# A change to a kernel

A Trainium2 kernel in raw Bass. Each change is traced through the code before it is run; then its result is given, and at the end why.

## The inputs

From the reference program:

~~~python
D_MODEL = 1024
BATCH = 1
SEQ = 2048
DEPTH = 1
GRID_W = 64
CTX_LEN = 256
N_BRANCH = 4
BR_W = D_MODEL // 4
HEAD_DIM = 64
N_HEADS = BR_W // HEAD_DIM
CHUNK = 128
NA_ROWS = 8
NA_COLS = 16
LORA_W = 64
LORA_A = 64
RW_IN = 3 * BR_W + LORA_W + LORA_A
POOL_WINDOWS = (2, 4, 8, 16)
EPS = 1e-6
GN_EPS = 64e-5
IN_COLS = 10 * BR_W + RW_IN + N_BRANCH * D_MODEL
SEGMENTS = (("gm_u", BR_W), ("gm_v", BR_W), ("gm_g", BR_W),
            ("na_q", BR_W), ("na_k", BR_W), ("na_v", BR_W), ("na_g", BR_W),
            ("rw_in", RW_IN), ("rw_g", BR_W),
            ("pl_p", BR_W), ("pl_g", BR_W),
            ("merge", N_BRANCH * D_MODEL))
kernel_name = "hybrid_gmlp_natten_rwkv7_pool_dit"
_drawn_inputs = setup_inputs
def setup_inputs(seed: int = 0) -> dict:
    key = jax.random.key(seed)
    ks = jax.random.split(key, 32)
    f32 = jnp.float32
    def nrm(k, shape, s):
        return jax.random.normal(k, shape, f32) * s
    L, D, H, N = DEPTH, D_MODEL, N_HEADS, HEAD_DIM
    return {
        "x": nrm(ks[0], (BATCH, SEQ, D), 1.0),
        "c": nrm(ks[1], (BATCH, D), 1.0),
        "ctx": nrm(ks[2], (BATCH, CTX_LEN, D), 1.0),
        "c_ctx": nrm(ks[3], (D,), 1.0),
        "ada_w": nrm(ks[4], (L, D, 3 * D), 0.5 * D ** -0.5),
        "ada_b": nrm(ks[5], (L, 3 * D), 0.02),
        "norm_g": 1.0 + nrm(ks[6], (L, D), 0.05),
        "w_in": nrm(ks[7], (L, D, IN_COLS), D ** -0.5),
        "gm_ln_g": 1.0 + nrm(ks[8], (L, H, N), 0.05),
        "gm_ln_b": nrm(ks[9], (L, H, N), 0.02),
        "gm_ws": nrm(ks[10], (L, H, CHUNK, CHUNK), CHUNK ** -0.5),
        "gm_bs": 1.0 + nrm(ks[11], (L, H, CHUNK), 0.05),
        "na_rpb": nrm(ks[12], (L, H, 2 * NA_ROWS - 1, 2 * NA_COLS - 1), 0.1),
        "rw_mu": jax.random.uniform(ks[13], (L, RW_IN), f32, 0.0, 1.0),
        "rw_w0": jax.random.uniform(ks[14], (L, 2, BR_W), f32, -6.0, -1.0),
        "rw_w2": nrm(ks[15], (L, 2, LORA_W, BR_W), 0.1),
        "rw_a0": nrm(ks[16], (L, 2, BR_W), 0.1),
        "rw_a2": nrm(ks[17], (L, 2, LORA_A, BR_W), 0.1),
        "rw_kk": 0.85 + nrm(ks[18], (L, BR_W), 0.05),
        "rw_ka": 1.0 + nrm(ks[19], (L, BR_W), 0.05),
        "rw_rk": nrm(ks[20], (L, H, N), 0.1),
        "rw_gn_g": 1.0 + nrm(ks[21], (L, BR_W), 0.05),
        "rw_gn_b": nrm(ks[22], (L, BR_W), 0.02),
        "pl_w": nrm(ks[23], (L, H, N, N), N ** -0.5),
        "pl_scale": 1.0 + nrm(ks[24], (L, BR_W), 0.1),
        "w_br": nrm(ks[25], (L, N_BRANCH, BR_W, D), BR_W ** -0.5),
        "w_out": nrm(ks[26], (L, D, D), D ** -0.5),
        "final_g": 1.0 + nrm(ks[27], (D,), 0.05),
    }
def setup_inputs(seed=0):
    import zlib
    import numpy as np
    out = dict(_drawn_inputs(seed))
    spreads = {}
    factors = {'ctx': 3.475,
     'c_ctx': 2.74,
     'ada_b': 3.502,
     'norm_g': 3.258,
     'gm_ln_g': 22.473,
     'gm_ln_b': 50.59,
     'gm_bs': 21.47,
     'na_rpb': 200.0,
     'rw_w2': 6.31,
     'rw_a0': 8.0,
     'rw_kk': 199.707,
     'rw_ka': 4.63,
     'rw_gn_g': 51.897,
     'rw_gn_b': 200.0,
     'pl_scale': 16.559}
    for name, (base, spread) in spreads.items():
        noise = np.random.default_rng([zlib.crc32(name.encode()), seed]).standard_normal(out[name].shape)
        drawn = base * np.exp(spread * noise) if base else spread * noise
        out[name] = __import__('jax').numpy.asarray(drawn.astype(out[name].dtype))
    for name, factor in factors.items():
        out[name] = (out[name] * factor).astype(out[name].dtype)
    return out
~~~

## The kernel

This version passes the check below. Parts that the changes do not touch are left out, as marked.

~~~python
import numpy as np
import concourse.bass as bass
from concourse import mybir
from contextlib import ExitStack
F32 = mybir.dt.float32
F32R = mybir.dt.float32r
ALU = mybir.AluOpType
ACT = mybir.ActivationFunctionType
AX = mybir.AxisListType
P = 128
D = 1024
KT = D // P
CTX = 256
SEQ = 2048
NT = CTX + SEQ
BLK = 512
NB = SEQ // BLK
BR = 256
CH = 64
# ... lines 20 to 22 left out
Z_CTX, Z_LAT = 1, CTX + 2
GRID = 64
NDR = 15
T_GU, T_GV, T_GG, T_Q, T_K, T_V, T_NG, T_RW, T_RG, T_PP, T_PG, T_END = 0, 2, 4, 6, 8, 10, 12, 14, 21, 23, 25, 27
# ... lines 27 to 31 left out
        self.sem = ctx.enter_context(nc.semaphore(name))
# ... lines 33 to 41 left out
def front_stage(nc, t, s):
# ... lines 43 to 51 left out
    with ExitStack() as ctx:
        sb = lambda name, shape, dt=F32: ctx.enter_context(nc.sbuf_tensor(name, shape, dt))
        sem = lambda name: ctx.enter_context(nc.semaphore(name))
        with ExitStack() as early:
            ada = early.enter_context(nc.sbuf_tensor("ada", [P, KT, 2 * D], F32))
            x0 = early.enter_context(nc.sbuf_tensor("x_rows_first", [P, 8, D], F32))
        hh, hl = sb("h_hi", [P, 7, 4, BLK], F32R), sb("h_lo", [P, 7, 4, BLK], F32R)
        wh, wl = sb("w_hi", [P, 7, 4, P], F32R), sb("w_lo", [P, 7, 4, P], F32R)
        raw = sb("w_raw", [P, 4, 4, P])
        zs = sb("z_slots", [P, 4, BLK])
        with ExitStack() as early:
            st = early.enter_context(nc.sbuf_tensor("h_stage", [P, KT, HALF], F32))
# ... lines 64 to 70 left out
        late, t2 = xr[:, 2, :], xr[:, 2:4, :].rearrange("p a (b t) -> p (a b) t", t=BLK)
        rows = zs[:, 1, :]
        ps = ctx.enter_context(nc.psum_tensor("proj_ps", [P, 8, BLK], F32))
# ... lines 74 to 86 left out
        w_sum, w_hi, w_lo, p_done = sem("w_sums"), sem("w_hi_ready"), sem("w_lo_ready"), sem("products_done")
# ... lines 88 to 92 left out
        V, A, T, G = nc.vector, nc.scalar, nc.tensor, nc.gpsimd
# ... lines 94 to 221 left out
        def _(act):
# ... lines 223 to 241 left out
            def modulate_first(j):
                for k in range(4, 8):
                    cols = st[:, k, j * BLK:(j + 1) * BLK]
# ... lines 245 to 263 left out
            def gates(turn):
                for q, n in ((Z11, 3), (Z22, 5), (Z21, 6), (Z12, 7)):
                    act.wait_ge(ev, turn * 7 + n)
                    A.activation(zs[:, q, :], zs[:, q, :], ACT.Sigmoid).then_inc(gated, 1)
# ... lines 268 to 273 left out
            A.activation(s["mod"][:, 1, 2 * KT:3 * KT], cc[:, 0, :], ACT.Silu).then_inc(silu_c, 1)
# ... lines 275 to 370 left out
        def _(dve):
# ... lines 372 to 381 left out
            def modulate_first(j):
                for k in range(4):
                    cols = st[:, k, j * BLK:(j + 1) * BLK]
# ... lines 385 to 401 left out
            def split_w(turn, i):
                dve.wait_ge(w_hi, turn * 7 + (i + 1))
                V.tensor_tensor(wl[:, i, :, :], raw[:, W_SOURCE[i], :, :], wh[:, i, :, :].bitcast(F32), ALU.subtract).then_inc(w_lo, 1)
# ... lines 405 to 616 left out
        def _(pe):
# ... lines 618 to 628 left out
            def product(turn, i, fresh=None, c=None):
                pe.wait_ge(w_lo, turn * 7 + (i + 1))
# ... lines 631 to 656 left out
            def single(half):
                turn = half * NTURN + SINGLE
                pe.wait_ge(w_lo, turn * 7 + 7)
# ... lines 660 to 706 left out
        self.sem = ctx.enter_context(nc.semaphore(name))
# ... lines 708 to 715 left out
    def after(self, eng, turn, result):
        eng.wait_ge(self.sem, turn * self.each + self.at[result])
# ... lines 718 to 727 left out
def recurrence_local_stage(nc, t, s, chain):
    with ExitStack() as ctx:
        sb = lambda name, shape, dt=F32: ctx.enter_context(nc.sbuf_tensor(name, shape, dt))
        sem = lambda name: ctx.enter_context(nc.semaphore(name))
# ... lines 732 to 759 left out
        ps = ctx.enter_context(nc.psum_tensor("rw_ps", [P, 8, BLK], F32))
# ... lines 761 to 787 left out
        def units(eng, prologue, unit):
# ... lines 789 to 797 left out
        def _(sp):
            def load(n):
# ... lines 800 to 803 left out
                sp.dma_start(zin[:], t["zT"][T_RW:T_RG, :, bass.ds(c0, RB + 2)].rearrange("k p t -> p k t")).then_inc(z_in, 16)
# ... lines 805 to 815 left out
            def turn(n, more):
                for d in range(2):
# ... lines 818 to 824 left out
                    if d == 0:
                        prep_v.after(sp, n, "bonus")
                        sp.dma_start(t["bonusT"][:, :, bass.ds(n * RB, RB)].rearrange("m p t -> p m t"), bst[:]).then_inc(b_stored, 16)
# ... lines 828 to 886 left out
        V, A, T = nc.vector, nc.scalar, nc.tensor
# ... lines 888 to 1143 left out
        def _(pe):
# ... lines 1145 to 1196 left out
            def unit(n, d, nxt):
# ... lines 1198 to 1328 left out
                for g in range(2):
                    for m in range(2):
                        at = g * 256 + m * CH
                        for part in range(3):
                            for q in range(2):
                                for c in range(2):
                                    ch = slice(m * P + q * CH, m * P + (q + 1) * CH)
                                    bh = Bt[half(c), g, ch]
                                    o_p, o_q = (ps[half(q), c, at + i * P:at + i * P + CH] for i in range(2))
# ... lines 1338 to 1348 left out
LATE = 4 * NC_ALL * CH
L_G, L_K, L_Q, L_V = 0, 0, NT, NT + SEQ
L_OUT = L_V + NT
L_BONUS, L_RG, L_BIAS, L_PROBS = L_OUT + BLK, L_OUT + 2 * BLK, L_OUT + 3 * BLK, L_OUT
L_W, L_ROWS = ((0, 2 * D), (0, 4 * D), (0, 6 * D), (1, 4 * D)), 2 * D
L_X, L_FG, L_BHI = 6 * D, 8 * D, 8 * D
def late_part(a, first, width):
    return a[:, :, first:first + width]
def recurrence_stage(nc, t, s):
    with ExitStack() as ctx:
        with ExitStack() as under:
            s["late"] = under.enter_context(nc.sbuf_tensor("late_rows", [P, 2, LATE], F32))
        chain = {"P": ctx.enter_context(nc.sbuf_tensor("chunk_p", [P, 2, NC_ALL, 2, CH], F32)),
                 "Q": ctx.enter_context(nc.sbuf_tensor("chunk_q", [P, 2, NC_ALL, 2, CH], F32)),
                 "tot": ctx.enter_context(nc.sbuf_tensor("chunk_decay", [P, 2, NC_ALL, 2], F32)),
                 "centre": ctx.enter_context(nc.sbuf_tensor("head_centre", [P, P], F32))}
        recurrence_local_stage(nc, t, s, chain)
        recurrence_chain_stage(nc, t, s, chain)
def recurrence_chain_stage(nc, t, s, chain):
    with ExitStack() as ctx:
        sb = lambda name, shape, dt=F32: ctx.enter_context(nc.sbuf_tensor(name, shape, dt))
        sem = lambda name: ctx.enter_context(nc.semaphore(name))
# ... lines 1371 to 1375 left out
        gt, rg = sb("g_in", [P, 2, 2, 2, BLK]), sb("rw_gate", [P, 2, 2, BLK])
        gin = sb("gm_in", [P, 2, 6, BLK])
        sq, rows, dev, gout = sb("norm_sq", [P, 2, BLK]), sb("norm_rows", [P, NCK, BR]), sb("norm_dev", [P, 3, 2, BLK]), sb("gm_out", [P, 2, 2, BLK])
        sums, nx, ny, nt = sb("norm_sums", [P, NK]), sb("norm_var", [P, 2, NK]), sb("norm_root", [P, 2, NK]), sb("norm_step", [P, 2, NK])
        gn = sb("gn_params", [P, 2, 2])
        wt = sb("gm_w_t", [P, 4, P])
        lnp, bs, bf = sb("gm_ln", [P, 2, 2]), sb("gm_bias", [P, 2, P]), sb("gm_bias_all", [P, 2, P])
        ada, ada_bias = sb("ada_gate", [P, 2, D]), sb("ada_gate_bias", [P, KT])
        gsc, grow = sb("silu_c_padded", [P, KT, 32]), sb("gate_row_parts", [P, 2 * P])
        ps = ctx.enter_context(nc.psum_tensor("chain_ps", [P, 8, BLK], F32))
        p_done, s_done = sem("state_products"), sem("states_done")
# ... lines 1387 to 1394 stand in the diff
        gm_n = Results(ctx, nc, "gm_vector_norm", ["sum0", "sum1", "x", "seed", "rows0", "rows1"])
        gm_v = Results(ctx, nc, "gm_vector", ["s0", "s1", "m0", "m1"])
# ... lines 1397 to 1399 left out
        rw_in_a = Results(ctx, nc, "rw_scalar_in", ["gate", "bonus0", "bonus1"])
# ... lines 1401 to 1403 left out
        rw_o = Results(ctx, nc, "rw_vector_sums", ["o0", "o1"])
# ... lines 1405 to 1409 left out
        o_p = Results(ctx, nc, "rw_products", ["o0", "o1"])
# ... lines 1411 to 1413 left out
        V, A, T, G = nc.vector, nc.scalar, nc.tensor, nc.gpsimd
        half = lambda h: slice(h * CH, (h + 1) * CH)
        z = lambda a, c: t["zT"][a:a + 2, :, c].rearrange("m p t -> p m t")
# ... lines 1417 to 1424 stand in the diff
        of_block = lambda b: dev[:, (b + 2) % 3]
        wraw = rows[:, 0:2, :].rearrange("p c (g q) -> p (c g) q", g=2)
# ... lines 1427 to 1433 left out
        def _(sp):
            cols = lambda b: slice(Z_LAT + b * BLK, Z_LAT + (b + 1) * BLK)
            def load_v(b):
                if b >= 2:
                    gm_p.after(sp, b - 2, "rows1")
                sp.dma_start(gin[:, b % 2, 2:4, :], z(T_GV, cols(b))).then_inc(v_in[b % 2], 16)
            def load_ug(b):
                if b >= 2:
                    gm_g.after(sp, b - 2, "ug")
                sp.dma_start(gin[:, b % 2, 0:2, :], z(T_GU, cols(b))).then_inc(ug_in[b % 2], 16)
                sp.dma_start(gin[:, b % 2, 4:6, :], z(T_GG, cols(b))).then_inc(ug_in[b % 2], 16)
            def load_g(b):
                lat = slice(CTX + b * BLK, CTX + (b + 1) * BLK)
                for d in range(2):
                    sp.dma_start(g_of(b)[:, d], t["gT"][d, :, :, lat].rearrange("m p t -> p m t")).then_inc(g_in[b % 2], 16)
            def load_y(b):
                lat = slice(CTX + b * BLK, CTX + (b + 1) * BLK)
                if b < 2:
                    gm_p.after(sp, b + 2, "rows1")
                    gm_g.after(sp, b + 2, "ug")
                else:
                    rw_o.after(sp, b - 2, "o1")
# ... lines 1456 to 1464 stand in the diff
                src = t["ada_w"].rearrange("l (k p) n -> p (l k) n", p=P)[:, 2 * n:2 * n + 2, 2 * D:3 * D]
                sp.dma_start(ada[:], src).then_inc(ada_in, 16)
            def load_na(m, first, name):
                rows = late_part(s["late"], first, NT)
                sp.dma_start(rows[:, :, 0:CTX], z(m, slice(Z_CTX, Z_CTX + CTX))).then_inc(s["na_in"][name], 16)
                sp.dma_start(rows[:, :, CTX:NT], z(m, slice(Z_LAT, Z_LAT + SEQ))).then_inc(s["na_in"][name], 16)
            def store(m, b, n):
                sp.dma_start(t["branchT"][m:m + 2, :, b * BLK:(b + 1) * BLK].rearrange("m p t -> p m t"), gout[:, n % 2]).then_inc(out_stored[n % 2], 16)
            sp.dma_start(wraw, t["gm_ws"].rearrange("l g p q -> p (l g) q")).then_inc(w_in, 16)
# ... lines 1474 to 1479 stand in the diff
            load_v(2)
# ... lines 1481 to 1494 left out
            load_y(0)
            load_gates(0)
            sp.wait_ge(s_done, 4 * 21 + 4)
            load_gates(3)
            gm_v.after(sp, 2, "m1")
            store(0, 2, 2)
# ... lines 1501 to 1514 stand in the diff
            for b in (1, 2):
# ... lines 1516 to 1519 left out
            sp.wait_ge(out_stored[1], 16 * 3)
            sp.wait_ge(out_stored[0], 16 * 4)
        @block.gpsimd
        def _(pool):
# ... lines 1524 to 1533 left out
            def load_na_bias():
                bias = late_part(s["late"], L_BIAS, NDR * GRID)
# ... lines 1536 to 1540 left out
            def mask_bias():
                masks, bias = s["na_masks"], late_part(s["late"], L_BIAS, NDR * GRID)
                pool.wait_ge(s["na_bias_in"], 16 * 4)
                for h in range(2):
                    w = bias[half(h), :, :].rearrange("p m (r c) -> p m r c", c=GRID)
                    for m in range(2):
                        masks.step(pool, G.affine_select(out=w[:, m, :, 0:GRID - 16], in_=w[:, m, :, 0:GRID - 16], compare_op=ALU.is_ge,
                                                         fill=-1e30, base=8, pattern=[[0, NDR], [1, GRID - 16]], channel_multiplier=-1))
                        masks.step(pool, G.affine_select(out=w[:, m, :, 16:GRID], in_=w[:, m, :, 16:GRID], compare_op=ALU.is_gt,
                                                         fill=-1e30, base=8 - 16, pattern=[[0, NDR], [-1, GRID - 16]], channel_multiplier=1))
            for b in range(NB):
# ... lines 1552 to 1564 stand in the diff
        def _(pe):
            def chain_step(i, d):
# ... lines 1567 to 1572 left out
            def turned_rows(b, c):
# ... lines 1574 to 1578 left out
                for p in range(2):
                    at = (c % 2) * BR + p * P
                    last = T.matmul(ps[:, r, at:at + P], gin[:, b % 2, 2 + p, c * P:(c + 1) * P], chain["centre"][:], start=True, stop=True)
# ... lines 1582 to 1602 left out
            def gate(n, i):
# ... lines 1604 to 1632 left out
            def outputs(b, p):
                pe.wait_ge(g_in[b % 2], 32 * (b // 2) + 32)
                if b >= 2:
                    rw_o.after(pe, b - 2, f"o{p}")
                elif b == 0:
                    gm_n.after(pe, NB - 1, f"rows{p}")
                for c in range(8):
                    for d in range(2):
                        for h in range(2):
                            ch = CC + b * 8 + c
                            i = ch if d == 0 else NC_ALL - 1 - ch + CC
                            last = T.matmul(ps[half(h), 6 * (b % 2) + p, c * CH:(c + 1) * CH], state(d, p, i)[half(h), :],
                                            g_of(b)[half(h), d, p, c * CH:(c + 1) * CH], start=(d == 0), stop=(d == 1))
                o_p.done(last, f"o{p}")
            def statistics(b):
                if b:
                    rw_x.after(pe, b - 1, "x")
                for p in range(2):
                    rw_a.after(pe, b, f"sq{p}")
                    for c in range(NCK):
                        at = b * NK + 4 * c + 2 * p
                        last = T.matmul(ps[:, 5, at:at + 2], sq[:, p, c * P:(c + 1) * P], s["heads"][:, 0:P:CH], start=True, stop=True)
                last.then_inc(st_p, 1)
# ... lines 1656 to 1665 left out
            outputs(0, 0)
            outputs(0, 1)
# ... lines 1668 to 1670 left out
            statistics(0)
            outputs(1, 0)
            outputs(1, 1)
            outputs(2, 0)
            statistics(1)
# ... lines 1676 to 1688 stand in the diff
            root_columns(3)
        @block.scalar
        def _(act):
            def gelu(b, name, of, arrived, n):
                act.wait_ge(arrived, n)
                gm_in_a.done(A.activation(gin[:, b % 2, of:of + 2, :], gin[:, b % 2, of:of + 2, :], ACT.Gelu_apprx_tanh), name)
# ... lines 1695 to 1707 stand in the diff
                for r in range(2):
                    gm_p.after(act, b, f"rows{r}")
# ... lines 1710 to 1713 left out
                    A.copy(wt[:], ps[:, 5, :].rearrange("p (g t) -> p g t", g=4)).then_inc(wt_set, 1)
                if b + 1 < NB:
# ... lines 1716 to 1731 stand in the diff
                    else:
                        gm_n.after(act, NB - 1, f"sum{p}")
                    rw_a.done(A.activation(sq[:, p, :], of_block(b)[:, p, :], ACT.Square), f"sq{p}")
# ... lines 1735 to 1744 left out
            act.wait_ge(gn_in, 32)
            gates(0)
            squares(0)
            gates(1)
# ... lines 1749 to 1759 stand in the diff
            q = late_part(s["late"], L_Q, SEQ)
            for cols in (slice(0, BLK), slice(BLK, SEQ)):
                A.activation(q[:, :, cols], q[:, :, cols], ACT.Copy, scale=CH ** -0.5).then_inc(s["na_q_scaled"], 1)
        @block.vector
        def _(dve):
# ... lines 1765 to 1793 left out
            def gated(b, p):
                gm_v.after(dve, b, f"s{p}")
                if p == 0:
                    gm_g.after(dve, b, "ug")
                    if b >= 2:
                        dve.wait_ge(out_stored[b % 2], 16)
# ... lines 1800 to 1805 left out
            V.tensor_copy(gsc[:, :, 0], s["mod"][:, 1, 2 * KT:3 * KT]).then_inc(gsc_set, 1)
# ... lines 1807 to 1809 left out
            def set_bias():
                dve.wait_ge(bias_in, 16 * 6)
                dve.wait_ge(wsum_ps, 1)
                for p in range(2):
                    V.scalar_tensor_tensor(bf[:, p, :], ps[:, 5, p * P:(p + 1) * P], lnp[:, 1, p:p + 1], bs[:, p, :], ALU.mult, ALU.add).then_inc(bias_set, 1)
            for b in range(NB):
                for j in range(2 * EACH):
                    chain_step(1 + AHEAD + b * EACH + j // 2, j % 2)
                    late = 0 if b else 4
# ... lines 1819 to 1832 left out
            def summed(b, p):
                if p == 0:
# ... lines 1835 to 1838 left out
                    dve.wait_ge(y_in[b % 2], 16 * (b // 2 + 1))
                o_p.after(dve, b, f"o{p}")
                rw_o.done(V.tensor_tensor(of_block(b)[:, p, :], ps[:, 6 * (b % 2) + p, :], gin[:, b % 2, p, :], ALU.add), f"o{p}")
            def statistics(b):
                if b >= 2:
                    dve.wait_ge(root_a, b - 1)
                dve.wait_ge(st_p, b + 1)
                if b == 2:
                    dve.wait_ge(ada_b_in, 16)
                    dve.wait_ge(gate_ps, NB + 1)
                    by_block = ps[:, 5, 2 * P:4 * P].rearrange("p (m j q) -> p j m q", m=2, q=32)
                    V.tensor_tensor(s["mod"][:, 0, 2 * KT:3 * KT].rearrange("p (j m) -> p j m", m=2), by_block[:, :, :, 0],
                                    ada_bias[:].rearrange("p (j m) -> p j m", m=2), ALU.add)
                seed(lambda ins, name: rw_x.own(dve, b, ins, name), ps[:, 5, b * NK:(b + 1) * NK], GN_EPS, b)
# ... lines 1853 to 1858 left out
            def finished(b):
# ... lines 1860 to 1870 left out
                dve.wait_ge(out_stored[b % 2], 16 * (2 + b // 2))
                rw_v.done(V.tensor_tensor(out_of(b), of_block(b), gate_of(b), ALU.mult), "out")
            def gated_bonus(b):
                rw_in_a.after(dve, GATES.index(b), "bonus1")
                V.tensor_tensor(bonus_of(b), bonus_of(b), gate_of(b), ALU.mult).then_inc(rw_c, 1)
            def gated_values(b):
                rw_in_a.after(dve, GATES.index(b), "bonus1")
                for p in range(2):
                    rw_a.after(dve, b, f"sq{p}")
                    x = of_block(b)[:, p, :]
                    V.scalar_tensor_tensor(x, x, gn[:, 0, p:p + 1], gate_of(b)[:, p, :], ALU.mult, ALU.mult).then_inc(rw_m, 1)
            def rooted(b, values, bonus):
# ... lines 1883 to 1888 left out
                if b < NB - 1:
                    dve.wait_ge(out_stored[b % 2], 16 * (2 + b // 2))
                for p in range(2):
                    x = of_block(b)[:, p, :]
                    rw_v.after(dve, b, f"n{p}")
                    rw_v.done(V.tensor_tensor(out_of(b)[:, p, :], x, bonus_of(b)[:, p, :], ALU.add), ("f", "out")[p])
            dve.wait_ge(gn_in, 32)
# ... lines 1896 to 1903 left out
            statistics(0)
            summed(1, 0)
            summed(1, 1)
            gated_bonus(3)
            summed(2, 0)
# ... lines 1909 to 1920 stand in the diff
            gated_values(3)
            rooted(3, 1, 0)
def attention_stage(nc, t, s):
    ROWS, KR, BAND = SEQ // GRID, 8, 8 * GRID
    PADW = 2 * GRID - 1
    KEYS = BAND + CTX
    with ExitStack() as ctx:
        sb = lambda name, shape, dt=F32: ctx.enter_context(nc.sbuf_tensor(name, shape, dt))
        sem = lambda name: ctx.enter_context(nc.semaphore(name))
        q, k, v, bias = (late_part(s["late"], *at) for at in ((L_Q, SEQ), (L_K, NT), (L_V, NT), (L_BIAS, NDR * GRID)))
# ... lines 1931 to 1934 left out
        pr = late_part(s["late"], L_PROBS, 2 * KEYS).rearrange("p r (m k) -> p r m k", m=2)
        prt = sb("probs_t", [P, 2, 2, KEYS])
        on = s["heads"]
# ... lines 1938 to 1941 left out
        dd, pg = sb("pool_diff", [P, 2, SEQ]), v[:, :, 0:SEQ]
        edge = sb("pool_edge", [P, 2, 2, EDGE])
        plw, pls = v[:, :, SEQ:SEQ + P], sb("pool_scale", [P, 2])
        ps = ctx.enter_context(nc.psum_tensor("na_ps", [P, 8, BLK], F32))
        pool_in, pg_in, plw_in, plw_set, diff_set = (sem(n) for n in ("pool_in", "pool_gate_in", "pool_w_in", "pool_w_set", "pool_diff_set"))
        pl_ps, pl_out, pl_silu, pl_stored = sem("pool_products"), sem("pool_out_ready"), sem("pool_silu"), s["pl_stored"]
# ... lines 1948 to 1955 left out
        bs = row("back_scalar", ["P0", "P1"])
# ... lines 1957 to 1960 left out
        V, A, T = nc.vector, nc.scalar, nc.tensor
        half = lambda h: slice(h * CH, (h + 1) * CH)
        side = lambda p, h: h if p == 0 else 1 - h
        EDGES = [r for r in range(ROWS) if r < 4 or r > ROWS - 4]
        def place(r):
            start = min(max(r - 4, 0), ROWS - KR)
# ... lines 1967 to 1969 left out
        valid = lambda r: 0 <= r < ROWS
        V_TURNS = 17
        def value_rows(n):
            return ve[:, 2 * n:2 * n + 2, :] if n < 9 else vo[:, 2 * (n - 9):min(2 * (n - 9) + 2, 15), :]
        def turned_values(n):
# ... lines 1975 to 1980 stand in the diff
            lat = slice(Z_LAT, Z_LAT + SEQ)
            z = lambda a, c: t["zT"][a:a + 2, :, c].rearrange("m p t -> p m t")
            for p in range(2):
                for h in range(2):
                    sp.dma_start(ng[half(p), side(p, h), :], t["zT"][T_NG + p, half(h), lat]).then_inc(loads["g"], 16)
            sp.dma_start(pp[:, EDGE:EDGE + SEQ], t["zT"][T_PP, :, lat]).then_inc(pool_in, 16)
            sp.dma_start(t["gateRow"].rearrange("(k p) -> p k", p=P), s["mod"][:, 0, 2 * KT:3 * KT]).then_inc(gate_out, 16)
            sp.wait_ge(v_turned, 17)
            sp.dma_start(pg, z(T_PG, lat)).then_inc(pg_in, 16)
            sp.wait_ge(plw_set, 1)
            for g in range(4):
                sp.dma_start(plw[half(g % 2), g // 2, half(g % 2)], t["pl_w"][0, g, :, :]).then_inc(plw_in, 16)
            sp.dma_start(pls[:], t["pl_scale"].rearrange("l (m p) -> p (l m)", p=P)).then_inc(plw_in, 16)
            sp.wait_ge(diff_set, 1)
            sp.dma_start(pp[:, EDGE:EDGE + SEQ], t["zT"][T_PP + 1, :, lat]).then_inc(pool_in, 16)
            for first, end in PARTS:
                if first == PARTS[1][0]:
                    sp.wait_ge(gate_out, 16)
                    fp.after(sp, D // GRID - 1, "S")
                    sp.dma_start(q[:, 0, 0:D], t["gateRow"].rearrange("(a d) -> a d", a=1).to_broadcast([P, D])).then_inc(gate_in, 16)
                    sp.wait_ge(diff_set, 2)
                    for m in range(KT):
                        sp.dma_start(s["wo_rows"][:, m * D:(m + 1) * D], t["w_out"][0, m * P:(m + 1) * P, :]).then_inc(s["wo_in"], 16)
                if end == ROWS:
                    fp.after(sp, ROWS - 1, "S")
                    sp.wait_ge(scaled, KT)
# ... lines 2007 to 2018 left out
            for b in range(NB):
                sp.wait_ge(pl_out, b + 1)
                c = slice(b * BLK, (b + 1) * BLK)
                sp.dma_start(t["branchT"][6:8, :, c].rearrange("m p t -> p m t"), pg[:, :, c]).then_inc(pl_stored, 16)
        @block.gpsimd
        def _(pool):
# ... lines 2025 to 2035 left out
            nc.gpsimd.memset(plw, 0.0).then_inc(plw_set, 1)
# ... lines 2037 to 2068 left out
        def _(act):
# ... lines 2070 to 2103 left out
            for b in range(NB):
                c = slice(b * BLK, (b + 1) * BLK)
                A.activation(pg[:, :, c], pg[:, :, c], ACT.Silu).then_inc(pl_silu, 1)
        @block.vector
        def _(dve):
# ... lines 2109 to 2115 left out
                                                      accum_out=x[:, 0:1]), f"b{p}")
                fv.done(V.tensor_scalar(x[:, 1:2], x[:, 0:1], -1.0, None, ALU.mult), f"n{p}")
# ... lines 2118 to 2123 stand in the diff
            v_copy(1)
            front(0, 1)
            for n in range(3, V_TURNS, 2):
                v_copy(n)
            for n in STEPS:
                if valid(n - 3):
                    r = n - 3
                    if r == 0:
                        dve.wait_ge(silu_done, 1)
# ... lines 2133 to 2138 stand in the diff
                    front(n, 0)
                    front(n, 1)
                if valid(n - 2):
# ... lines 2142 to 2145 left out
                    by_pair = rsum[:, :].rearrange("p (m o) -> p m o", o=1).to_broadcast([P, 2, CH])
# ... lines 2147 to 2151 left out
                if SCALED <= n < SCALED + KT:
                    if n == SCALED:
                        dve.wait_ge(gate_in, 16)
# ... lines 2155 to 2168 stand in the diff
                start = place(r)[0]
                pe.wait_ge(q_scaled, 1 if (r + 1) * GRID <= BLK else 2)
# ... lines 2171 to 2178 left out
            def turn_values():
                pe.wait_ge(loads["v"], 32)
                for n in range(V_TURNS):
# ... lines 2182 to 2184 left out
                    for a, c0 in enumerate(tiles):
# ... lines 2186 to 2201 left out
            def values(r):
                start, odd, _ = place(r)
                bs.after(pe, r, "P1")
# ... lines 2205 to 2215 left out
            def pool_products(b):
                if b == 0:
# ... lines 2218 to 2227 stand in the diff
            turn_values()
            for n in STEPS:
# ... lines 2230 to 2235 left out
                if n >= ROWS and n < ROWS + 2:
                    pool_products(n - ROWS)
# ... lines 2238 to 2242 left out
def merge_and_output_stage(nc, t, s):
    NP, NTT = 4, SEQ // P
    with ExitStack() as ctx:
        sb = lambda name, shape, dt=F32: ctx.enter_context(nc.sbuf_tensor(name, shape, dt))
        sem = lambda name: ctx.enter_context(nc.semaphore(name))
# ... lines 2248 to 2252 left out
        gate, br, w = s["merge_gate"], s["merge_rows"], s["merge_w"]
        b_lo, w_lo = merge_rows_of(s["late_lo"]), [merge_w_of(s["late_lo"], i) for i in range(4)]
        y, y_hi, y_lo = split("y", [P, KT, BLK])
        b_hi, w_hi = (s["late_lo"][:, 1, L_BHI:L_BHI + D].rearrange("p (k t) -> p k t", k=2), sb("mb_hi", [P, 2, BLK], F32R)[:]), sb("mw_hi", [P, 4, 2, D], F32R)
# ... lines 2257 to 2260 left out
        ps = ctx.enter_context(nc.psum_tensor("late_ps", [P, 4, 2, BLK], F32))
        w_in, w_h, w_l = s["w_in"], sem("w_hi_ready"), sem("w_lo_ready")
        b_in, b_h, b_l = s["rows_in"], sem("b_hi_ready"), sem("b_lo_ready")
        wo_h, wo_l = sem("wo_hi_ready"), sem("wo_lo_ready")
        gate_in = s["gate_in"]
        units, gated, added = sem("merge_products"), sem("gated"), sem("y_added")
# ... lines 2267 to 2274 left out
        V, A, T = nc.vector, nc.scalar, nc.tensor
# ... lines 2276 to 2281 left out
        def _(sp):
# ... lines 2283 to 2291 left out
            for n in range(NB):
                for i in range(4):
                    for p in range(NP):
                        if p == 3 and (n, i) < (NB - 1, 2):
                            sp.wait_ge(units, 16 * n + 4 * i + 4)
# ... lines 2297 to 2305 left out
                    if n == 0 and i == 1:
                        sp.dma_start(fg, t["final_g"].rearrange("(a d) -> a d", a=1).to_broadcast([P, D])).then_inc(fg_in, 16)
# ... lines 2308 to 2313 left out
        def _(act):
            def split_w(i, h):
                act.wait_ge(w_in[i][h], 16)
                A.copy(w_hi[:, i, :, h * BLK:(h + 1) * BLK], w_part(w, i, h)).then_inc(w_h, 1)
            def split_b(n, i):
                act.wait_ge(b_in[i % 2], 32 * n + 16 * (i // 2) + 16)
                A.copy(b_hi[i % 2], br[:, i % 2, :, :]).then_inc(b_h, 1)
# ... lines 2321 to 2375 left out
        def _(dve):
            def split_w(i, h):
                dve.wait_ge(w_h, 2 * i + h + 1)
                V.tensor_tensor(w_part(w_lo, i, h), w_part(w, i, h), plain(w_hi[:, i, :, h * BLK:(h + 1) * BLK]), ALU.subtract).then_inc(w_l, 1)
            def split_b(n, i):
                dve.wait_ge(b_h, 4 * n + i + 1)
                V.tensor_tensor(b_lo[:, i % 2, :, :], br[:, i % 2, :, :], plain(b_hi[i % 2]), ALU.subtract).then_inc(b_l, 1)
# ... lines 2383 to 2388 left out
            def multiply(n, i, p):
                dve.wait_ge(gate_in[p][i % 2], 32 * n + 16 * (i // 2) + 16)
                dve.wait_ge(units, 16 * n + 4 * i + p + 1)
                to = gate(p) if i else pair(y, p)
                V.tensor_tensor(to, gate(p), ps[:, p, :, :], ALU.mult).then_inc(gated, 1)
            def add(n, i, p):
# ... lines 2395 to 2397 left out
                V.tensor_tensor(pair(y, p), pair(y, p), gate(p), ALU.add).then_inc(added, 1)
# ... lines 2399 to 2441 left out
            for b in range(2):
                cols = slice(b * BLK, (b + 1) * BLK)
# ... lines 2444 to 2447 left out
                end_v.step(dve, V.tensor_tensor(xr[:, 1, cols], xr[:, 1, cols], ps[:, 3, b, :], ALU.add))
            dve.wait_ge(end_a.sem, 4)
            end_v.step(dve, V.reciprocal(rs[:, 1:2], rt[:, 1:2]))
            end_v.step(dve, V.scalar_tensor_tensor(xr[:, 1, :], xr[:, 1, :], rs[:, 1:2], fg, ALU.mult, ALU.mult))
# ... lines 2452 to 2457 stand in the diff
                    pe.wait_ge(b_l, 4 * n + i + 1)
                if i:
# ... lines 2460 to 2462 left out
                for c in range(2):
                    cols = slice((2 * p + c) * P, (2 * p + c + 1) * P)
                    for k in range(2):
                        o, hi, lo = ps[:, p, c, :], w_hi[:, i, k, cols], w_lo[i][:, k, cols]
                        T.matmul(o, hi, b_hi[i % 2][:, k, :], start=(k == 0), stop=False)
                        T.matmul(o, hi, b_lo[:, i % 2, k, :], start=False, stop=False)
                        last = T.matmul(o, lo, b_hi[i % 2][:, k, :], start=False, stop=(k == 1))
                last.then_inc(units, 1)
            def tile_upper(q):
                rows = slice(q * P, (q + 1) * P)
                pe.wait_ge(gated, 13 + q)
                for k in range(KT):
# ... lines 2475 to 2486 left out
            def tile(n, q):
                rows = slice(q * P, (q + 1) * P)
                pe.wait_ge(gated, 16 * n + 13 + q)
                if (n, q) == (NB - 1, 3):
                    for b in range(2):
                        for k in range(KT):
                            o, cols = ps[:, q, b, :], slice(b * BLK, (b + 1) * BLK)
# ... lines 2494 to 2498 left out
                else:
                    for k in range(KT):
                        if q == 0 and k % 2 == 0:
                            pe.wait_ge(y_l, 4 * n + k // 2 + 1)
                        for b in range(2):
                            o, cols = ps[:, q, b, :], slice(b * BLK, (b + 1) * BLK)
# ... lines 2505 to 2519 left out
def late_stages(nc, t, s):
    EDGE = 8
    with ExitStack() as ctx:
        sem = lambda name: ctx.enter_context(nc.semaphore(name))
        s["late_lo"] = ctx.enter_context(nc.sbuf_tensor("late_lo", [P, 2, LATE], F32R))
# ... lines 2525 to 2527 left out
        ctx.enter_context(nc.sbuf_tensor("wo_rows_end", [P, 8 * EDGE], F32))
# ... lines 2529 to 2540 left out
    half, first = L_W[i]
# ... lines 2542 to 2561 left out
        sem = lambda name: ctx.enter_context(nc.semaphore(name))
# ... lines 2563 to 2586 left out
~~~

## The check

Each version is built for the chip and then run in the instruction-level simulator with its race detector on. The run must end, and the outputs must be finite and agree with the reference within bounds. A version can fail by a data race, a semaphore race, a deadlock, NaN or inf, wrong values, a read of memory that it has not written, or a refusal by the build. The simulator fills memory that was never written with NaN and refuses most reads of bytes that still belong to an earlier tile.

## Change 1, to the kernel above

~~~diff
--- before.py
+++ after.py
@@ -1387,8 +1387,8 @@
         ada_in, ada_b_in, gate_ps, gate_row, gsc_set = (sem(n) for n in ("ada_gate_in", "ada_gate_bias_in", "gate_products", "gate_row_set", "silu_c_set"))
         w_in, bias_in, gn_in = sem("gm_w_in"), sem("gm_bias_in"), sem("gn_in")
         wt_ps, wt_set, wsum_ps, bias_set = (sem(n) for n in ("gm_w_turned", "gm_w_set", "gm_w_sums", "gm_bias_set"))
-        v_in, ug_in, g_in, y_in, b_in, out_stored = ([sem(f"{n}{i}") for i in range(2)] for n in ("gm_v_in", "gm_ug_in", "g_in", "rw_y_in", "rw_bonus_in", "out_stored"))
-        b3_in = sem("rw_last_bonus_in")
+        v_in, ug_in, g_in, y_in, out_stored = ([sem(f"{n}{i}") for i in range(2)] for n in ("gm_v_in", "gm_ug_in", "g_in", "rw_y_in", "out_stored"))
+        b_in = [sem(f"rw_gates_in{b}") for b in range(NB)]
         newton = [f"n{i}{x}" for i in range(3) for x in "abcd"]
         gm_in_a = Results(ctx, nc, "gm_scalar_in", ["v", "u"])
         gm_a = Results(ctx, nc, "gm_scalar", ["sq0", "sq1", "g"])
@@ -1417,8 +1417,8 @@
         by_head = lambda a: a.rearrange("p (k j) -> p k j", j=CH)
         spread = lambda a: a.rearrange("p (k o) -> p k o", o=1).to_broadcast([P, a.shape[1], CH])
         flat = lambda a: a.rearrange("p a b -> p (a b)")
-        bonus_of = lambda b: late_part(s["late"], L_BONUS, BLK) if b == NB - 1 else gin[:, b % 2, 4:6, :]
-        gate_of = lambda b: late_part(s["late"], L_RG, BLK) if b == NB - 1 else rg[:, b % 2]
+        bonus_of = lambda b: late_part(s["late"], L_BONUS, BLK) if b == NB - 1 else gt[:, 0, 0] if b == 2 else gin[:, b, 4:6, :]
+        gate_of = lambda b: late_part(s["late"], L_RG, BLK) if b == NB - 1 else gt[:, 0, 1] if b == 2 else rg[:, b]
         g_of = lambda b: (late_part(s["late"], L_G + (b - 2) * 2 * BLK, 2 * BLK).rearrange("p d (m t) -> p d m t", m=2) if b >= 2
                           else gt[:, b])
         out_of = lambda b: late_part(s["late"], L_OUT, BLK) if b == NB - 1 else gout[:, b % 2]
@@ -1456,9 +1456,8 @@
                 sp.dma_start(gin[:, b % 2, 0:2, :], t["yT"][0, :, :, lat].rearrange("m p t -> p m t")).then_inc(y_in[b % 2], 16)
             def load_gates(b):
                 lat = slice(CTX + b * BLK, CTX + (b + 1) * BLK)
-                arrived = b3_in if b == NB - 1 else b_in[b % 2]
-                sp.dma_start(bonus_of(b), t["bonusT"][:, :, lat].rearrange("m p t -> p m t")).then_inc(arrived, 16)
-                sp.dma_start(gate_of(b), z(T_RG, cols(b))).then_inc(arrived, 16)
+                sp.dma_start(bonus_of(b), t["bonusT"][:, :, lat].rearrange("m p t -> p m t")).then_inc(b_in[b], 16)
+                sp.dma_start(gate_of(b), z(T_RG, cols(b))).then_inc(b_in[b], 16)
             def load_ada(n):
                 if n:
                     sp.wait_ge(gate_ps, n)
@@ -1474,6 +1473,13 @@
             load_v(0)
             load_ug(0)
             load_ada(0)
+            for n, name in enumerate(("gm_ln_g", "gm_ln_b")):
+                sp.dma_start(lnp[:, n, :], t[name].rearrange("l (m h) n -> (h n) (l m)", h=2)).then_inc(bias_in, 16)
+            for g in range(4):
+                sp.dma_start(bs[half(g % 2), g // 2, :], t["gm_bs"][0, g:g + 1, :].to_broadcast([CH, P])).then_inc(bias_in, 16)
+            sp.dma_start(ada_bias[:], t["ada_b"].rearrange("l (m p) -> p (l m)", p=P)[:, 2 * KT:3 * KT]).then_inc(ada_b_in, 16)
+            sp.dma_start(gn[:, 0, :], t["rw_gn_g"].rearrange("l (m p) -> p (l m)", p=P)).then_inc(gn_in, 16)
+            sp.dma_start(gn[:, 1, :], t["rw_gn_b"].rearrange("l (m p) -> p (l m)", p=P)).then_inc(gn_in, 16)
             load_v(1)
             load_ug(1)
             load_g(0)
@@ -1501,14 +1507,15 @@
             load_y(1)
             load_gates(1)
             sp.wait_ge(s_done, 4 * (STEPS + 1))
+            o_p.after(sp, 0, "o1")
+            load_gates(2)
+            load_y(2)
             sp.dma_start(late_part(s["late"], L_Q, SEQ), z(T_Q, slice(Z_LAT, Z_LAT + SEQ))).then_inc(s["na_in"]["q"], 16)
-            load_y(2)
             gm_v.after(sp, 3, "m1")
             store(0, 3, 3)
+            load_y(3)
             load_na(T_V, L_V, "v")
-            load_y(3)
             rw_v.after(sp, 0, "out")
-            load_gates(2)
             store(4, 0, NB)
             o_p.after(sp, 3, "o1")
             load_na(T_K, L_K, "k")
@@ -1552,13 +1559,12 @@
                 if b == NB - 2:
                     pool.wait_ge(s_done, 4 * 21 + 4)
                     load_na_bias()
-                if b == NB - 1:
-                    mask_bias()
                 roots(gm_g, b, lambda: gm_n.after(pool, b, "seed"), (nx[:, b % 2], ny[:, b % 2]))
                 gm_a.after(pool, b, "g")
                 gm_in_a.after(pool, b, "u")
                 gm_v.earlier(pool, b, "m1")
                 gm_g.done(G.tensor_tensor(dev[:, 1], gin[:, b % 2, 0:2, :], gin[:, b % 2, 4:6, :], ALU.mult), "ug")
+            mask_bias()
             for b in range(NB - 1):
                 roots(rw_g, b, lambda: rw_x.after(pool, b, "seed"), (nx[:, b % 2], ny[:, b % 2]))
         @block.tensor
@@ -1676,13 +1682,13 @@
             root_columns(0)
             outputs(2, 1)
             outputs(3, 0)
-            outputs(3, 1)
             pe.wait_ge(gate_row, 1)
             rw_x.after(pe, 1, "x")
             for m in range(2):
                 last = T.transpose(ps[:, 5, 2 * P + m * P:2 * P + (m + 1) * P], grow[:, m * P:(m + 1) * P], s["ident"][:])
             last.then_inc(gate_ps, 1)
             statistics(2)
+            outputs(3, 1)
             root_columns(1)
             statistics(3)
             root_columns(2)
@@ -1695,13 +1701,6 @@
             def gelus(b):
                 gelu(b, "v", 2, v_in[b % 2], 16 * (b // 2 + 1))
                 gelu(b, "u", 0, ug_in[b % 2], 32 * (b // 2 + 1))
-            for n, name in enumerate(("gm_ln_g", "gm_ln_b")):
-                act.dma_start(lnp[:, n, :], t[name].rearrange("l (m h) n -> (h n) (l m)", h=2)).then_inc(bias_in, 16)
-            for g in range(4):
-                act.dma_start(bs[half(g % 2), g // 2, :], t["gm_bs"][0, g:g + 1, :].to_broadcast([CH, P])).then_inc(bias_in, 16)
-            act.dma_start(ada_bias[:], t["ada_b"].rearrange("l (m p) -> p (l m)", p=P)[:, 2 * KT:3 * KT]).then_inc(ada_b_in, 16)
-            act.dma_start(gn[:, 0, :], t["rw_gn_g"].rearrange("l (m p) -> p (l m)", p=P)).then_inc(gn_in, 16)
-            act.dma_start(gn[:, 1, :], t["rw_gn_b"].rearrange("l (m p) -> p (l m)", p=P)).then_inc(gn_in, 16)
             gelu(0, "v", 2, v_in[0], 16)
             gelu(0, "u", 0, ug_in[0], 32)
             for b in range(NB):
@@ -1716,16 +1715,13 @@
                     gelus(b + 1)
                 gm_a.done(A.activation(gin[:, b % 2, 4:6, :], gin[:, b % 2, 4:6, :], ACT.Silu), "g")
             def gates(b):
-                if b == NB - 1:
-                    act.wait_ge(b3_in, 32)
-                else:
-                    act.wait_ge(b_in[b % 2], 32 * (b // 2 + 1))
+                act.wait_ge(b_in[b], 32)
                 rw_in_a.done(A.activation(gate_of(b), gate_of(b), ACT.Silu), "gate")
                 for p in range(2):
                     bonus = bonus_of(b)[:, p, :]
                     rw_in_a.done(A.activation(bonus, bonus, ACT.Identity, bias=gn[:, 1, p:p + 1]), f"bonus{p}")
-            def squares(b, pairs=(0, 1)):
-                for p in pairs:
+            def squares(b):
+                for p in range(2):
                     rw_o.after(act, b, f"o{p}")
                     if b:
                         act.wait_ge(st_p, b)
@@ -1749,11 +1745,10 @@
             gates(3)
             squares(1)
             spread_roots(0)
+            gates(2)
             squares(2)
             spread_roots(1)
-            squares(3, (0,))
-            gates(2)
-            squares(3, (1,))
+            squares(3)
             spread_roots(2)
             spread_roots(3)
             act.wait_ge(s["na_in"]["q"], 16)
@@ -1909,12 +1904,12 @@
             statistics(1)
             finished(0)
             summed(2, 1)
+            gated_bonus(2)
             summed(3, 0)
+            statistics(2)
             summed(3, 1)
-            statistics(2)
+            gated_values(2)
             finished(1)
-            gated_values(2)
-            gated_bonus(2)
             statistics(3)
             last_roots()
             rooted(2, 0, 1)
@@ -1975,6 +1970,7 @@
             w = value_rows(n).shape[1]
             return ps[:, 4 + n % 4, 0:w * BR].rearrange("p (a c) -> p a c", c=BR)
         STEPS = range(ROWS + 3)
+        POOLED = (0, 2, 4, 0)
         PARTS = ((0, 16), (16, 28), (28, ROWS))
         @block.sync
         def _(sp):
@@ -2118,6 +2114,15 @@
             def v_copy(n):
                 dve.wait_ge(v_turned, n + 1)
                 V.tensor_copy(value_rows(n), turned_values(n)).then_inc(v_copied[1], 1)
+            def pooled(b):
+                if b == 0:
+                    dve.wait_ge(plw_in, 16 * 5)
+                dve.wait_ge(pl_silu, b + 1)
+                dve.wait_ge(pl_ps, b + 1)
+                for p in range(2):
+                    gate = pg[:, p, b * BLK:(b + 1) * BLK]
+                    last = V.scalar_tensor_tensor(gate, ps[:, POOLED[b] + p, :], pls[:, p:p + 1], gate, ALU.mult, ALU.mult)
+                last.then_inc(pl_out, 1)
             dve.wait_ge(wins_zero, 1)
             dve.wait_ge(win_set, 1)
             front(0, 0)
@@ -2133,6 +2138,8 @@
                     bot.after(dve, r, "OT")
                     cols = ng[:, :, r * GRID:(r + 1) * GRID]
                     bvg.done(V.tensor_tensor(cols, ps[:, 7, BR:BR + P].rearrange("c (h q) -> c h q", h=2), cols, ALU.mult), "g")
+                    if r == ROWS - 2:
+                        pooled(0)
                 if n and valid(n):
                     order = [0, 1, 4, 2, 3] + list(range(ROWS - 3, ROWS))
                     dve.wait_ge(win_set, order.index(n if n in EDGES else 4) + 1)
@@ -2155,14 +2162,8 @@
                         dve.wait_ge(s["wo_in"], 16 * KT)
                     rows = s["wo_rows"][:, (n - SCALED) * D:(n - SCALED + 1) * D]
                     V.tensor_tensor(rows, rows, q[:, 0, 0:D], ALU.mult).then_inc(scaled, 1)
-            dve.wait_ge(plw_in, 16 * 5)
-            for b in range(NB):
-                dve.wait_ge(pl_silu, b + 1)
-                dve.wait_ge(pl_ps, b + 1)
-                for p in range(2):
-                    gate = pg[:, p, b * BLK:(b + 1) * BLK]
-                    last = V.scalar_tensor_tensor(gate, ps[:, 2 * (b % 2) + p, :], pls[:, p:p + 1], gate, ALU.mult, ALU.mult)
-                last.then_inc(pl_out, 1)
+            for b in range(1, NB):
+                pooled(b)
         @block.tensor
         def _(pe):
             def scores(r):
@@ -2218,10 +2219,10 @@
                     pe.wait_ge(diff_set, 2)
                     pe.wait_ge(plw_in, 16 * 5)
                     fv.after(pe, ROWS - 1, "b1")
-                if b >= 2:
-                    pe.wait_ge(pl_out, b - 1)
+                if b == NB - 1:
+                    pe.wait_ge(pl_out, 1)
                 for p in range(2):
-                    last = T.matmul(ps[:, 2 * (b % 2) + p, :], plw[:, p, :], dd[:, p, b * BLK:(b + 1) * BLK], start=True, stop=True)
+                    last = T.matmul(ps[:, POOLED[b] + p, :], plw[:, p, :], dd[:, p, b * BLK:(b + 1) * BLK], start=True, stop=True)
                 last.then_inc(pl_ps, 1)
             pe.wait_ge(loads["k"], 32)
             scores(0)
@@ -2452,6 +2453,21 @@
         @block.tensor
         def _(pe):
             def unit(n, i, p):
+                if (n, i, p) == (0, 0, 0):
+                    parts = [(c, k) for c in range(2) for k in range(2)]
+                    col = lambda c: slice(c * P, (c + 1) * P)
+                    pe.wait_ge(w_h, 1)
+                    pe.wait_ge(b_h, 1)
+                    for c, k in parts:
+                        T.matmul(ps[:, 0, c, :], w_hi[:, 0, k, col(c)], b_hi[0][:, k, :], start=(k == 0), stop=False)
+                    pe.wait_ge(w_l, 1)
+                    for c, k in parts:
+                        T.matmul(ps[:, 0, c, :], w_lo[0][:, k, col(c)], b_hi[0][:, k, :], start=False, stop=False)
+                    pe.wait_ge(b_l, 1)
+                    for c, k in parts:
+                        last = T.matmul(ps[:, 0, c, :], w_hi[:, 0, k, col(c)], b_lo[:, 0, k, :], start=False, stop=(k == 1))
+                    last.then_inc(units, 1)
+                    return
                 if n == 0 and p % 2 == 0:
                     pe.wait_ge(w_l, 2 * i + p // 2 + 1)
                 if p == 0:
~~~

### Trace

1. Hunks in order.
- Semaphores: `b_in` becomes four, `b3_in` goes.
- `bonus_of(2)` and `gate_of(2)` move to `gt[:, 0, 0]` and `gt[:, 0, 1]`.
- `load_gates` increments `b_in[b]`.
- SP takes over nine small loads (`lnp`, `bs`, `ada_bias`, `gn`) from ACT.
- SP loads gates(2) and y(2) before q, and y(3) before V.
- Pool runs `mask_bias` after the gm loop.
- PE: `outputs(3, 1)` goes behind the transposes and `statistics(2)`.
- ACT: `gates` waits and `squares` are simplified; `gates(2)` goes before `squares(2)`.
- DVE: `gated_bonus(2)`, `statistics(2)` and `gated_values(2)` move.
- Attention: `POOLED` banks (0, 2, 4, 0); `pooled(0)` runs inside the DVE loop; PE waits `pl_out` only for b=3.
- Merge: the first unit has its own order and its own waits.

2. Is `gt[:, 0]` free when gates(2) arrive? `gt` is [P,2,2,2,BLK], so `gt[:, 0, 0]` is [P,2,BLK], the shape of the old target. Those bytes are `g_of(0)`, loaded under `g_in[0]` and read by `outputs(0, 0)` and `outputs(0, 1)` after PE's wait. Each output ends with `o_p.done(last, ...)`, and SP now has `o_p.after(sp, 0, "o1")` ahead of `load_gates(2)`. The Trainium skill (TensorE page) states that matmuls complete in program order, so "o1" covers both outputs. `load_g(2)` goes to the late rows. No printed line reads `gt[:, 0]` later as g.

3. Semaphore counts for gates. Each `b_in[b]` gets 16+16, and `gates(b)` waits for 32. For b=3 the target stays in the late rows. No shared count remains. The net growth is one semaphore; the total cannot be formed from the print.

4. Who reads gates(2)? ACT applies Silu to `gate_of(2)` and Identity to the bonus. DVE waits `rw_in_a.after(dve, GATES.index(b), "bonus1")`. ACT's order is still 0, 1, 3, 2, so a `GATES` that fitted before still fits. `rooted(2, 0, 1)` expects block 2 as first of the values and second of the bonuses: DVE issues `gated_bonus(3)` then `gated_bonus(2)`, and `gated_values(2)` then `gated_values(3)`. The indices hold.

5. The moved small loads. `bias_in` receives 2+4 loads, and `set_bias` waits `16 * 6`. `gn_in` gets 32 and `ada_b_in` 16, as waited. `half` is in the enclosing scope, the loop names `n` and `name` are shadowed by parameters in the helper functions, and no helper uses `g`. SP has no printed wait ahead of them, so ACT's wait on `gn_in` is fed early.

6. Does the SP queue cycle? After `s_done` SP waits o_p(0,o1). PE needs g0 and the gm block 3 rows, and the earlier `load_y(1)` already waited for gm_p(3). `load_y(2)` then waits rw_o(0,o1), which DVE gives in `summed(0)`. Next comes gm_v(3), m1, then `load_y(3)` on rw_o(1,o1), which is `summed(1, 1)`, ahead of `finished(0)` on DVE. Only then does SP wait rw_v(0,out). `finished(0)` waits `out_stored[0]` at 32, and store(0,2,2) was issued before. `finished(1)` wants `out_stored[1]` at 32, and store(0,3,3) precedes it. Nothing in this stretch waits for q or V. No cycle here.

7. Tracing DVE, PE and ACT together. DVE: finished(0), summed(2,1), gated_bonus(2), summed(3,0), statistics(2), summed(3,1), gated_values(2), finished(1). gated_bonus(2) needs ACT `gates(2)`, which sits after spread_roots(0); finished(0) needs that too, so ACT goes ahead. `squares(2)` needs o1 of block 2, given before gated_bonus(2). PE `statistics(2)` needs sq(2) and rw_x(1), both earlier. summed(3,0) needs outputs(3,0), which PE issues before the transposes. DVE `statistics(2)` waits `gate_ps` at 5, filled by the transposes ahead of it; `gate_row` has its producer in unprinted lines. outputs(3,1) waits rw_o(1,o1) only, and writes bank 7, whose last reader was summed(1,1). Then root_columns(1) and spread_roots(1), finished(1), and statistics(3) with `root_a` at 2. The chain unwinds.

8. Buffers under that order. `of_block` slots: b=0 uses 2, b=1 uses 0, b=2 uses 1, b=3 uses 2. summed(3,0) follows finished(0). `gated_values(2)` overwrites slot 1 in place, and its wait on `sq{p}` of block 2 orders it behind ACT's squares. `squares(3)` rewrites `sq` only after `st_p` reaches 3, that is after statistics(2). Bank 5 is rewritten by PE `statistics(3)` only after rw_x(2,"x"), and the `by_block` read precedes that seed chain on DVE.

9. Pool. `mask_bias` waits for 64 on loads that `load_na_bias` started at b=2. Moving it behind gm_g(3) releases gm earlier, and rw_g still comes after it. The mask's 960 columns begin at `L_BIAS`, beyond `L_RG` and its 512 columns. No overlap.

10. Can `pooled(0)` hang DVE? It is met at n=33 (r=30), before DVE's r=31 normalising. It needs `plw_in` 80, `pl_silu` 1 and `pl_ps` 1. PE issues pool_products(0) at n=32, needing fv(31,"b1") from DVE n=31 and `diff_set` 2. SP issues the `plw_in` loads before any wait on late rows. `pl_silu` comes after ACT's row loop: the printed ACT results are "P0" and "P1", copies that feed `values(r)`, and r=31's values precede DVE's normalising of r=31. So by those names ACT need not wait for DVE's later half of n=33. ACT's loop body is left out; a wait there on that half would deadlock, but no printed line shows one.

11. Pool banks. b=0 uses 0,1; b=1 uses 2,3; b=2 uses 4,5; b=3 uses 0,1 again, behind `pl_out` ≥ 1, and `pooled(0)` increments on its last read. b=2 has no wait now. Earlier users of 4,5 include turned values, long copied. If row probabilities are turned there, `bs.after(pe, r, "P1")` in `values(31)` orders ACT's copies before later PE work. OT is bank 7. The lines that place the other reads and the call for b=2 are left out. `pooled` then waits `pl_ps` b+1, and its STT has one PSUM tensor input, which is legal.

12. Merge unit (0,0,0). `w_h` 1 is ACT's split_w(0,0), columns 0 to 511, and the unit uses 0 to 255. `b_h` 1 is `b_hi[0]`. The lo·hi terms follow `w_l` 1, and hi·`b_lo` follows `b_l` 1. The two c groups are in separate 2 KiB banks, each opened once with `start=(k == 0)`, so the zero-region clearing described by the Trainium skill (PSUM page) does not cross them. The three products are the same, only reordered. `units` gets one increment on the last matmul.

13. Weighing. Every printed buffer has an ordering wait, and counts agree. Riskiest is bank 4/5 for b=2 together with `pooled(0)` before DVE's r=31 work; the lines closing them are `bs.after(pe, r, "P1")` and PE's issue at n=32. For the reused gate buffer, `o_p.after(sp, 0, "o1")` closes it. The forecast is that the version passes, with the remaining doubt in unprinted attention lines.

Verdict before the run: it passes the check (chance of passing: 80 in 100).

### Result

The version passed the check. It also gave the right result on a Trainium2 chip.

## Why change 1 passed

A near version failed with a semaphore race:

~~~text
SemaphoreRace: SP (I-14913) increments semaphore 207:rw_bonus_in0 from 32 to 48 and is not ordered after Activation (I-16087)'s wait for it >= 32, which can be met by SP (I-14899) (incremented it to 16), SP (I-14900) (incremented it to 32) and also by SP (I-14900) (incremented it to 32) and this update: on hardware the wait may pass after either.
~~~

From that version to this one:

~~~diff
--- before.py
+++ after.py
@@ -1388,6 +1388,6 @@
         w_in, bias_in, gn_in = sem("gm_w_in"), sem("gm_bias_in"), sem("gn_in")
         wt_ps, wt_set, wsum_ps, bias_set = (sem(n) for n in ("gm_w_turned", "gm_w_set", "gm_w_sums", "gm_bias_set"))
-        v_in, ug_in, g_in, y_in, b_in, out_stored = ([sem(f"{n}{i}") for i in range(2)] for n in ("gm_v_in", "gm_ug_in", "g_in", "rw_y_in", "rw_bonus_in", "out_stored"))
-        b3_in = sem("rw_last_bonus_in")
+        v_in, ug_in, g_in, y_in, out_stored = ([sem(f"{n}{i}") for i in range(2)] for n in ("gm_v_in", "gm_ug_in", "g_in", "rw_y_in", "out_stored"))
+        b_in = [sem(f"rw_gates_in{b}") for b in range(NB)]
         newton = [f"n{i}{x}" for i in range(3) for x in "abcd"]
         gm_in_a = Results(ctx, nc, "gm_scalar_in", ["v", "u"])
@@ -1457,7 +1457,6 @@
             def load_gates(b):
                 lat = slice(CTX + b * BLK, CTX + (b + 1) * BLK)
-                arrived = b3_in if b == NB - 1 else b_in[b % 2]
-                sp.dma_start(bonus_of(b), t["bonusT"][:, :, lat].rearrange("m p t -> p m t")).then_inc(arrived, 16)
-                sp.dma_start(gate_of(b), z(T_RG, cols(b))).then_inc(arrived, 16)
+                sp.dma_start(bonus_of(b), t["bonusT"][:, :, lat].rearrange("m p t -> p m t")).then_inc(b_in[b], 16)
+                sp.dma_start(gate_of(b), z(T_RG, cols(b))).then_inc(b_in[b], 16)
             def load_ada(n):
                 if n:
@@ -1717,8 +1716,5 @@
                 gm_a.done(A.activation(gin[:, b % 2, 4:6, :], gin[:, b % 2, 4:6, :], ACT.Silu), "g")
             def gates(b):
-                if b == NB - 1:
-                    act.wait_ge(b3_in, 32)
-                else:
-                    act.wait_ge(b_in[b % 2], 32 * (b // 2 + 1))
+                act.wait_ge(b_in[b], 32)
                 rw_in_a.done(A.activation(gate_of(b), gate_of(b), ACT.Silu), "gate")
                 for p in range(2):
~~~

The place most likely to break is the moved `load_gates(2)`. Before change 1 it stood behind `rw_v.after(sp, 0, "out")`. `finished(0)` multiplies by `gate_of(0)`, so that wait put the load behind ACT's `gates(0)`. Now `o_p.after(sp, 0, "o1")` stands directly before it, and `outputs` has no printed wait on ACT's gates. That wait frees the bytes of `gt[:, 0]`, but it does not order a counter.

The near version kept `b_in[b % 2]`, so blocks 0 and 2 shared `rw_bonus_in0`. `gates(0)` waited for 32, filled by the two loads of block 0. The first load of block 2 took the semaphore from 32 to 48 with nothing placing it after that wait or after the two increments that the wait counted. The message names this: SP (I-14913) against Activation (I-16087), the wait in `gates(0)`, which is the only printed wait for 32 on that semaphore.

Here `b_in = [sem(f"rw_gates_in{b}") for b in range(NB)]` gives each block its own semaphore. It reaches only 32, from that block's two loads, and `act.wait_ge(b_in[b], 32)` needs both.

The rule comes from the message. The Trainium skill's DMA page gives the chip side: in-flight DMAs that share a semaphore can fill each other's count, so each slot in flight needs its own.

The trace in hindsight. Step 3 decided it: 16+16 per `b_in[b]`, a wait at 32, "No shared count remains". It did not connect this with the moved load, which is what made sharing unsafe.

Step 7 is false in "waits rw_o(1,o1) only": `outputs(3, 1)` also waits `g_in[1]` at 32 * 1 + 32 = 64. Step 10's "before any wait on late rows" holds for the waits on attention rows, but it is false if it means the buffer `late_rows`: `sp.wait_ge(v_turned, 17)` precedes the `plw_in` loads, and `v` is a late part.

Steps 7, 10 and 11 rest partly on left-out lines, and step 11 only supposes which row work used banks 4 and 5 earlier. The pass settles the checker's side of the doubts about a hang in `pooled(0)` and about banks 4 and 5; the right result on the chip is one run.

To carry over. When a DMA load is moved ahead of a wait that indirectly ordered it after another engine's semaphore wait, check whether both loads increment one semaphore. Freeing the destination bytes need not order the counter; a later load's increment that the wait does not count must come after the wait or after the increments that the wait counted, or go to another semaphore.
